# A change to a kernel

A Trainium2 kernel in Tile for eight cores. Each change is traced through the code before it is run; then its result is given, and at the end why.

## The inputs

From the reference program:

~~~python
D_MODEL = 2048
BATCH = 1
SEQ = 256
DEPTH = 1
HEAD_DIM = 128
N_HEAD_SLOTS = 8
DILATED_GROUPS = ((128, 1), (512, 4), (2048, 16))
N_GROUPS = len(DILATED_GROUPS)
ATTN_WIDTH = N_HEAD_SLOTS * HEAD_DIM
POOL_WINDOWS = (2, 4, 8, 16)
N_POOL_GROUPS = len(POOL_WINDOWS)
POOL_WIDTH = D_MODEL // 2
POOL_GROUP = POOL_WIDTH // N_POOL_GROUPS
N_BRANCHES = 2
SPLIT_SIZES = (N_GROUPS * ATTN_WIDTH,
               N_GROUPS * ATTN_WIDTH,
               N_GROUPS * ATTN_WIDTH,
               ATTN_WIDTH,
               POOL_WIDTH,
               POOL_WIDTH,
               N_BRANCHES * D_MODEL)
IN_WIDTH = sum(SPLIT_SIZES)
DEEPNORM_ALPHA = (2.0 * DEPTH) ** 0.25
DEEPNORM_BETA = (8.0 * DEPTH) ** -0.25
LN_EPS = 1e-5
NEG_INF = -1e30
kernel_name = "hybrid_dilated_attn_pool_gated_deepnorm"
_drawn_inputs = setup_float32
def setup_float32(seed: int = 0) -> dict:
    key = jax.random.key(0)
    ks = jax.random.split(key, 11)
    f32 = jnp.float32
    x = jax.random.normal(ks[0], (BATCH, SEQ, D_MODEL), f32)
    w_in = jax.random.normal(ks[1], (DEPTH, D_MODEL, IN_WIDTH), f32) * D_MODEL ** -0.5
    b_gate = jax.random.normal(ks[2], (DEPTH, N_BRANCHES * D_MODEL), f32) * 0.02
    w_pool = jax.random.normal(ks[3], (DEPTH, N_POOL_GROUPS, POOL_GROUP, POOL_GROUP), f32) * POOL_GROUP ** -0.5
    pool_scale = 1.0 + 0.02 * jax.random.normal(ks[4], (DEPTH, POOL_WIDTH), f32)
    w_proj_attn = jax.random.normal(ks[5], (DEPTH, ATTN_WIDTH, D_MODEL), f32) * ATTN_WIDTH ** -0.5 * DEEPNORM_BETA
    w_proj_pool = jax.random.normal(ks[6], (DEPTH, POOL_WIDTH, D_MODEL), f32) * POOL_WIDTH ** -0.5 * DEEPNORM_BETA
    w_out = jax.random.normal(ks[7], (DEPTH, D_MODEL, D_MODEL), f32) * D_MODEL ** -0.5 * DEEPNORM_BETA
    ln_gamma = 1.0 + 0.02 * jax.random.normal(ks[8], (DEPTH, D_MODEL), f32)
    ln_beta = 0.02 * jax.random.normal(ks[9], (DEPTH, D_MODEL), f32)
    return {"x": x, "w_in": w_in, "b_gate": b_gate, "w_pool": w_pool, "pool_scale": pool_scale,
            "w_proj_attn": w_proj_attn, "w_proj_pool": w_proj_pool, "w_out": w_out,
            "ln_gamma": ln_gamma, "ln_beta": ln_beta}
def setup_float32(seed=0):
    import zlib
    import numpy as np
    out = dict(_drawn_inputs(seed))
    spreads = {}
    factors = {'b_gate': 8.0,
     'pool_scale': 8.0,
     'w_proj_attn': 3.109,
     'ln_gamma': 2.862,
     'ln_beta': 2.783}
    for name, (base, spread) in spreads.items():
        noise = np.random.default_rng([zlib.crc32(name.encode()), seed]).standard_normal(out[name].shape)
        drawn = base * np.exp(spread * noise) if base else spread * noise
        out[name] = __import__('jax').numpy.asarray(drawn.astype(out[name].dtype))
    for name, factor in factors.items():
        out[name] = (out[name] * factor).astype(out[name].dtype)
    return out
def setup_inputs():
    return {k: jnp.asarray(v).astype(jnp.bfloat16) for k, v in setup_float32(0).items()}
~~~

## The kernel

This version passes the check below.

~~~python
import concourse.bass as bass
import concourse.tile as tile
from concourse import mybir
from concourse.libnrt import (
    TRN2_NUM_CORES_PER_NODE as NODE,
    PhysicalAddress,
    get_dma_mask_from_physical,
    logical_to_physical_core_id,
)
F32 = mybir.dt.float32
BF16 = mybir.dt.bfloat16
I32 = mybir.dt.int32
ACTF = mybir.ActivationFunctionType
ALU = mybir.AluOpType
AX = mybir.AxisListType
ET = mybir.EngineType
ALPHA = 2.0 ** 0.25
EPS = 1e-5
SCALE = 128.0 ** -0.5
ALLC = ("core_a", "core_b", "hbm")
def input_shard_spec():
    return {
        "w_pool": (None, ("core_a", "core_b"), None, "hbm"),
        "pool_scale": (None, ALLC),
        "w_proj_attn": (None, None, ALLC),
        "w_proj_pool": (None, None, ALLC),
        "w_out": (None, None, ALLC),
        "ln_gamma": (None, ALLC),
        "ln_beta": (None, ALLC),
    }
def kernel(tc, ins, outs):
    nc = tc.nc
    x, w_in, out = ins["x"], ins["w_in"], outs[0]
    wcol = w_in[0].rearrange("(k p) (n c) -> p k n c", p=128, c=256)
    with (
        tc.sbuf_pool(name="sb", bufs=1) as sb,
        tc.sbuf_pool(name="wp", bufs=4) as wp,
        tc.psum_pool(name="ps", bufs=1) as ps,
        tc.manual_schedule(engines={ET.PE, ET.SP, ET.Activation, ET.Pool, ET.DVE}),
    ):
        def S(shape, dt, name):
            return sb.tile(shape, dt, name=name)
        def P(shape, dt, tag, name):
            return ps.tile(shape, dt, name=name, tag=tag)
        mm = nc.tensor.matmul
        x_sb = [S([128, 2, 256], BF16, f"x{i}") for i in range(2)]
        xT = [S([128, 2, 256], BF16, f"xT{i}") for i in range(2)]
        xq = S([128, 128], BF16, "xq")
        xTq = S([128, 128], BF16, "xTq")
        every_q = S([128, 8, 128], BF16, "every_q")
        xo = S([128, 256], BF16, "xo")
        xTo = S([128, 256], BF16, "xTo")
        xTh = S([128, 256], BF16, "xTh")
        every_x = S([128, 8, 2, 128], BF16, "every_x")
        xres = S([128, 2, 256], BF16, "xres")
        wpool = S([128, 2, 128], BF16, "wpool")
        gam = S([128, 256], BF16, "gam")
        bet = S([128, 256], BF16, "bet")
        prm = S([128, 5], BF16, "prm")
        cmf = S([128, 2, 4, 256], BF16, "cmf")
        va = S([128, 2, 2, 128], BF16, "va")
        vb = S([128, 2, 128], BF16, "vb")
        uo = S([128, 2, 128], BF16, "uo")
        pks = S([128, 2, 256], BF16, "pks")
        every_ya = S([128, 8, 256], BF16, "every_ya")
        every_yp = S([128, 8, 256], BF16, "every_yp")
        every_m = [[S([128, 8, 128], BF16, f"every_m{j}{t}") for t in range(2)] for j in range(2)]
        every_st = [S([128, 8, 6], F32, f"every_st{t}") for t in range(2)]
        every_o = [[S([128, 2, 256], BF16, f"every_o{t}{d}") for d in range(4)] for t in range(2)]
        shared = [every_q, every_x, cmf, va, vb, uo, pks, every_ya, every_yp, *every_m[0], *every_m[1], *every_st, *every_o[0], *every_o[1]]
        ident = S([128, 128], BF16, "ident")
        ones = S([128, 512], BF16, "ones")
        nc.gpsimd.memset(ones[:], 1.0)
        nc.gpsimd.affine_select(ident[:], ones[:, 0:128], [[-1, 128]], ALU.is_equal, 0.0, base=0, channel_multiplier=1)
        def ld_x(eng, i):
            eng.dma_start(out=x_sb[i][:], in_=x[0, :, i * 256:(i + 1) * 256].rearrange("(t p) c -> p t c", p=128))
        def arms(engines):
            for arm in tc.SwitchCoreId(engines, n=4 * NODE):
                phys = [logical_to_physical_core_id(lg, arm.node_id_4 & 1, trn_type="TRN2") for lg in range(NODE)]
                lg = phys.index(arm.pa.phys)
                yield arm, phys, lg, lg % 8
        wdma = nc.sync.dma_start
        w0 = [wp.tile([128, 4, 2, 256] if i == 2 else [128, 2, 4, 256], BF16, name=("cm0", "cm1", "tm0", "cm2")[i], tag="w") for i in range(4)]
        ld_x(nc.sync, 0)
        for arm, phys, lg, rank in arms([ET.SP]):
            p_, h_ = divmod(rank, 2)
            c0, cz = h_ * 12 + p_, h_ * 8 + 36 + p_
            def static_cm(i, w):
                for kk in range(2):
                    wdma(out=w[:, kk, 0:3, :], in_=wcol[:, 2 * i + kk, c0:c0 + 9:4, :])
                wdma(out=w[:, :, 3, :], in_=wcol[:, 2 * i:2 * i + 2, cz, :])
            w = w0[0]
            wdma(out=w[:, 0, 0:3, :], in_=wcol[:, 0, c0:c0 + 9:4, :])
            wdma(out=w[:, :, 3, :], in_=wcol[:, 0:2, cz, :])
            ld_x(nc.sync, 1)
            wdma(out=xq[:], in_=x[0, h_ * 128:h_ * 128 + 128, 512 + p_ * 128:640 + p_ * 128])
            wdma(out=w[:, 1, 0:3, :], in_=wcol[:, 1, c0:c0 + 9:4, :])
            static_cm(1, w0[1])
            wdma(out=xo[:], in_=x[0, h_ * 128:h_ * 128 + 128, 1024 + p_ * 256:1280 + p_ * 256])
            t0_, dt_ = h_ * 8 + 24 + p_, h_ * 4 + 4
            for kk in range(4):
                wdma(out=w0[2][:, kk], in_=wcol[:, kk, t0_:t0_ + dt_ + 1:dt_, :])
            static_cm(2, w0[3])
        pid = nc.sync.partition_id()
        pair = pid // 2
        hb = pid % 2
        wt = dict(zip((("cm", 0), ("cm", 1), ("tm", 0), ("cm", 2)), w0))
        def ld_cm(i):
            w = wt["cm", i] = wp.tile([128, 2, 4, 256], BF16, name=f"cm{i}", tag="w")
            for kk in range(2):
                wdma(out=w[:, kk, 0:3, :], in_=wcol[:, 2 * i + kk, bass.ds(hb * 12 + pair, 3, step=4), :])
                if kk == 0:
                    wdma(out=w[:, :, 3, :], in_=wcol[:, 2 * i:2 * i + 2, bass.ds(hb * 8 + 36 + pair, 1), :].rearrange("p k n c -> p k (n c)"))
        def ld_tm(i):
            w = wt["tm", i] = wp.tile([128, 4, 2, 256], BF16, name=f"tm{i}", tag="w")
            wdma(out=w[:, :, 0, :], in_=wcol[:, 4 * i:4 * i + 4, bass.ds(hb * 8 + 24 + pair, 1), :].rearrange("p k n c -> p k (n c)"))
            wdma(out=w[:, :, 1, :], in_=wcol[:, 4 * i:4 * i + 4, bass.ds(hb * 12 + 28 + pair, 1), :].rearrange("p k n c -> p k (n c)"))
        def ld_g(i):
            w = wt["g", i] = wp.tile([128, 4, 2, 256], BF16, name=f"g{i}", tag="w")
            return [
                wdma(out=w[:, :, b, :], in_=wcol[:, 4 * i:4 * i + 4, bass.ds(pid + 48 + 8 * b, 1), :].rearrange("p k n c -> p k (n c)"))
                for b in range(2)]
        def ld_p(i):
            w = wt["p", i] = S([128, 8, 256], BF16, "p1") if i == 1 else wp.tile([128, 8, 256], BF16, name=f"p{i}", tag="w")
            src = (ins["w_proj_attn"][0], ins["w_proj_pool"][0], ins["w_out"][0, 0:1024], ins["w_out"][0, 1024:2048])[i]
            v = src.rearrange("(r p) d -> p r d", p=128)
            n = 4 if i < 2 else 2
            return [wdma(out=w[:, h:h + n, :], in_=v[:, h:h + n, :]) for h in range(0, 8, n)]
        def ld_small(i):
            if i == 0:
                for a in range(2):
                    wdma(out=wpool[:, a], in_=ins["w_pool"][0, 0, a * 128:(a + 1) * 128])
                for b in range(2):
                    wdma(out=prm[:, 2 * b:2 * b + 2],
                         in_=ins["b_gate"][0, b * 2048:(b + 1) * 2048].rearrange("(h j c) -> c h j", h=8, c=128)[:, bass.ds(pid, 1), :].rearrange("c h j -> c (h j)"))
                wdma(out=prm[:, 4:5], in_=ins["pool_scale"][0].rearrange("(c a) -> c a", a=1))
            elif i == 1:
                wdma(out=xres[:], in_=x[0].rearrange("(t p) (h c) -> p t h c", p=128, h=8)[:, :, bass.ds(pid, 1), :].rearrange("p t h c -> p t (h c)"))
            else:
                return [wdma(out=gam[:], in_=ins["ln_gamma"][0].partition_broadcast(128)),
                        wdma(out=bet[:], in_=ins["ln_beta"][0].partition_broadcast(128))]
        loads = [(ld_cm, i) for i in range(3, 8)] + [(ld_tm, i) for i in range(1, 4)] + [
            (ld_g, 0), (ld_g, 1), (ld_small, 0), (ld_g, 2), (ld_g, 3), (ld_p, 0), (ld_p, 1), (ld_p, 2), (ld_small, 1), (ld_p, 3)]
        def after(dmas, insts):
            for d in dmas:
                for i in insts:
                    tc.add_manual_dep(d.ins, i.ins.name, mybir.DependencyInfo(mybir.DependencyClass.Sync, mybir.DependencyReason.DATA),
                                      reason="keep the DMA queues free for an exchange")
        def load_next():
            nxt = loads.pop(0)
            dmas = nxt[0](*nxt[1:])
            if loads and loads[0][0] is ld_small:
                load_next()
            return dmas
        vpid = nc.vector.partition_id()
        Di = S([128, 256], I32, "Di")
        nc.gpsimd.iota(Di[:], [[-1, 256]], base=128, channel_multiplier=1)
        obi = S([128, 256], I32, "obi")
        nc.gpsimd.iota(obi[:], [[1, 256]], base=1, channel_multiplier=0)
        Bi = [S([128, 256], I32, f"Bi{b}") for b in range(2)]
        for b in range(2):
            nc.gpsimd.iota(Bi[b][:], [[1, 256]], base=-128 * b, channel_multiplier=-1)
        epst = S([128, 1], F32, "epst")
        nc.gpsimd.memset(epst[:], 4 * EPS)
        w4 = S([128, 4], F32, "w4")
        for g, w in enumerate((2, 4, 8, 16)):
            nc.gpsimd.memset(w4[:, g:g + 1], float(w))
        Df = S([128, 256], F32, "Df")
        mask = S([128, 3, 256], F32, "mask")
        ge = S([128, 256], F32, "ge")
        tmpi = S([128, 256], I32, "tmpi")
        tmpf = S([128, 256], F32, "tmpf")
        wv = S([128, 1], F32, "wv")
        rc = S([128, 256], F32, "rc")
        band = [S([128, 256], BF16, f"band{b}") for b in range(2)]
        Bf = S([128, 256], F32, "Bf")
        b1 = S([128, 256], F32, "b1")
        def const_a():
            nc.vector.tensor_copy(Df[:], Di[:])
            nc.vector.tensor_scalar(ge[:], Df[:], 0.0, None, ALU.is_ge)
            nc.vector.tensor_scalar(tmpf[:], Df[:], 128.0, None, ALU.is_le)
            nc.vector.tensor_tensor(mask[:, 0, :], ge[:], tmpf[:], ALU.mult)
        def const_b(g):
            nc.vector.tensor_scalar(tmpi[:], Di[:], (0, 3, 15)[g], None, ALU.bitwise_and)
            nc.vector.tensor_copy(tmpf[:], tmpi[:])
            nc.vector.scalar_tensor_tensor(mask[:, g, :], tmpf[:], 0.0, ge[:], ALU.is_equal, ALU.mult)
        def const_c():
            nc.vector.tensor_scalar(mask[:], mask[:], 1e30, -1e30, ALU.mult, ALU.add)
            nc.vector.tensor_copy(wv[:], w4[:, bass.ds(vpid // 2, 1)])
            nc.vector.tensor_copy(rc[:], obi[:])
            nc.vector.tensor_scalar(rc[:], rc[:], wv[:], None, ALU.min)
            nc.vector.reciprocal(rc[:], rc[:])
        def const_d(b):
            nc.vector.tensor_copy(Bf[:], Bi[b][:])
            nc.vector.tensor_scalar(b1[:], Bf[:], wv[:], None, ALU.is_lt)
            nc.vector.scalar_tensor_tensor(b1[:], Bf[:], 0.0, b1[:], ALU.is_ge, ALU.mult)
            nc.vector.tensor_tensor(b1[:], b1[:], rc[:], ALU.mult)
            nc.vector.scalar_tensor_tensor(band[b][:], Bf[:], 0.0, b1[:], ALU.is_equal, ALU.subtract)
        consts = [const_a, lambda: const_b(1), lambda: const_b(2), const_c, lambda: const_d(0), lambda: const_d(1)]
        with tc.collective(replica_groups=[list(range(8))], shared_outs=[t[:] for t in shared], sems=10) as cc:
            done = cc.sems[9]
            sent, sources = [], []
            def bcast(dst, src, k):
                inc = cc.remote_dma_broadcast_einops(dst, src, remote_sem=cc.sems[k], repeat="R p f -> S p R f", local_sem=done)
                sent.append(nc.gpsimd.remote_dma_broadcast_local_sem_inc)
                sources.append(src)
                cc.wait_inc(cc.sems[k], inc, acquire=[dst])
            def pair_exchange(k, plan, acquire):
                for arm in tc.SwitchCoreId([ET.Pool], n=4 * NODE):
                    phys = [logical_to_physical_core_id(lg, arm.node_id_4 & 1, trn_type="TRN2") for lg in range(NODE)]
                    lg = phys.index(arm.pa.phys)
                    moves = plan(lg % 2)
                    trs, used = [], 0
                    for to_mate, n, src, dst in moves:
                        pd = phys[lg ^ 1] if to_mate else phys[lg]
                        engines = ((1 << n) - 1) << used
                        used += n
                        assert get_dma_mask_from_physical(arm.pa.phys, pd) & engines == engines
                        pa = PhysicalAddress.from_phys(pd)
                        trs.append(bass.RemoteDMATransfer(
                            dma_engine_mask=engines, srcs=[src],
                            dsts=[bass.Dst(dst, rid=pa.rid, pnc=pa.pnc, write_sem=cc.sems[k].sem)],
                            alu_op=bass.HOSTGEN_ALU_COPY))
                    cc.remote_dma_fused(trs, local_sem=done)
                sent.append(16)
                sources.extend(src for _, _, src, _ in moves)
                cc.wait_inc(cc.sems[k], 16, acquire=acquire)
            px1 = P([128, 256], BF16, "b3", "px1k")
            pcm = [P([128, 2, 256], F32, f"b{s}", f"pcm{s}") for s in range(4)]
            po2 = [P([128, 256], F32, f"b{6 + t}", f"pout{t}") for t in range(2)]
            def xpose(i):
                px = P([128, 2, 256], BF16, "b5", f"px{i}")
                for kk in range(2):
                    for t in range(2):
                        nc.tensor.transpose(px[:, kk, t * 128:(t + 1) * 128], x_sb[i][:, t, kk * 128:(kk + 1) * 128], ident[:])
                nc.vector.tensor_copy(xT[i][:], px[:])
            px0 = [P([128, 128], BF16, f"b{4 + t}", f"px0{t}") for t in range(2)]
            def xpose0(kk, t, dst):
                nc.tensor.transpose(dst, x_sb[0][:, t, kk * 128:(kk + 1) * 128], ident[:])
            def xTk(k):
                if k < 4:
                    return xT[k // 2][:, k % 2, :]
                if k < 8:
                    return every_q[:, 2 * (k - 4):2 * (k - 4) + 2, :].rearrange("p a b -> p (a b)")
                p, kk = divmod(k - 8, 2)
                return every_x[:, 2 * p:2 * p + 2, kk, :]
            def xTt(k, t):
                return every_x[:, k // 2 * 2 - 8 + t, k % 2, :] if k >= 8 else xTk(k)[:, t * 128:(t + 1) * 128]
            def qshare():
                pxq = P([128, 128], BF16, "b4", "pxq")
                nc.tensor.transpose(pxq[:], xq[:], ident[:])
                nc.scalar.copy(xTq[:], pxq[:])
                bcast(every_q[:], xTq[:], 0)
            def xshare():
                pxo = P([128, 256], BF16, "b4", "pxo")
                for kk in range(2):
                    nc.tensor.transpose(pxo[:, kk * 128:(kk + 1) * 128], xo[:, kk * 128:(kk + 1) * 128], ident[:])
                nc.vector.tensor_copy(xTh[:], pxo[:])
            def xsend(mm_op):
                after([nc.vector.tensor_copy(xTo[:], xTh[:])], [mm_op])
                bcast(every_x[:].rearrange("p r k t -> p r (k t)"), xTo[:], 1)
            def run_consts(n):
                for _ in range(min(n, len(consts))):
                    consts.pop(0)()
            def warm(t, stop):
                mm(po2[t][:], ones[:, 0:128], ones[:, 0:256], start=True, stop=stop)
            for i in range(8):
                warm(i % 2, i < 6)
            nc.scalar.preload_act_table(ACTF.Exp)
            for t in range(2):
                xpose0(0, t, px0[t][:])
                (nc.scalar.copy if t else nc.vector.tensor_copy)(xT[0][:, 0, t * 128:(t + 1) * 128], px0[t][:])
            for t in range(2):
                xpose0(1, t, px1[:, t * 128:(t + 1) * 128])
            nc.vector.tensor_copy(xT[0][:, 1, :], px1[:])
            ptm = [P([128, 2, 2, 128], F32, f"b{4 + t}", f"ptm{t}") for t in range(2)]
            def tm_mm(i, ks=range(4)):
                for kk in ks:
                    k = 4 * i + kk
                    for t in range(2):
                        op = mm(ptm[t][:].rearrange("p a b c -> p (a b c)"), xTt(k, t),
                           wt["tm", i][:, kk].rearrange("p a b -> p (a b)"), start=(k == 0), stop=(k == 15))
                return op
            for i in range(8):
                for kk in range(2):
                    if i == 0 and kk == 1:
                        qshare()
                        xpose(1)
                    if i == 1 and kk == 1:
                        xshare()
                    if i == 0 and kk == 0:
                        for t in range(2):
                            for s in range(4):
                                for h in range(2):
                                    mm(pcm[s][:, h, t * 128:(t + 1) * 128], w0[0][:, 0, s, h * 128:(h + 1) * 128], xT[0][:, 0, t * 128:(t + 1) * 128],
                                       start=(t == 0 and h == 0), stop=False)
                        continue
                    for s in range(4):
                        for h in range(2):
                            mm(pcm[s][:, h, :], wt["cm", i][:, kk, s, h * 128:(h + 1) * 128], xTk(2 * i + kk),
                               start=False, stop=(i == 7 and kk == 1 and h == 1))
                run_consts(1)
                if i < 7:
                    load_next()
                if i == 1:
                    xsend(tm_mm(0))
                    load_next()
            cms = S([128, 2, 4, 256], BF16, "cms")
            after(load_next(), [(nc.vector.tensor_copy if s % 2 == 0 else nc.scalar.copy)(cms[:, :, s, :], pcm[s][:]) for s in range(4)])
            pair_exchange(2, lambda h: [
                (True, 8, cms[:, 1 - h].rearrange("p a b -> p (a b)"), cmf[:, h].rearrange("p a b -> p (a b)")),
                (False, 8, cms[:, h].rearrange("p a b -> p (a b)"), cmf[:, h].rearrange("p a b -> p (a b)")),
            ], [cmf[:]])
            tm_mm(1)
            load_next()
            tm_mm(2, range(0, 2))
            s0 = P([128, 3, 128], F32, "b2", "s0")
            for g in range(3):
                mm(s0[:, g, :], cmf[:, 0, g, 0:128], cmf[:, 1, g, 0:128], start=(g == 0), stop=(g == 2))
            s1a = P([128, 2, 256], F32, "b3", "s1a")
            s1b = P([128, 256], F32, "b1", "s1b")
            for g in range(3):
                mm(s1a[:, g, :] if g < 2 else s1b[:], cmf[:, 0, g, 128:256], cmf[:, 1, g, :], start=(g != 1), stop=(g != 0))
            tm_mm(2, range(2, 4))
            load_next()
            tm_mm(3)
            sm1 = S([128, 3, 256], F32, "sm1")
            sm0 = S([128, 3, 128], F32, "sm0")
            mx = S([128, 2], F32, "mx")
            e0 = S([128, 3, 128], BF16, "e0")
            e1 = S([128, 3, 256], BF16, "e1")
            den = S([128, 2], F32, "den")
            rden = S([128, 2], F32, "rden")
            nc.vector.scalar_tensor_tensor(sm0[:], s0[:], SCALE, mask[:, :, 128:256], ALU.mult, ALU.add)
            nc.vector.tensor_reduce(mx[:, 0:1], sm0[:], AX.XY, ALU.max, negate=True)
            nc.scalar.activation(e0[:], sm0[:], ACTF.Exp, bias=mx[:, 0:1], accum_out=den[:, 0:1])
            nc.vector.scalar_tensor_tensor(sm1[:, 0:2, :], s1a[:], SCALE, mask[:, 0:2, :], ALU.mult, ALU.add)
            nc.vector.scalar_tensor_tensor(sm1[:, 2, :], s1b[:], SCALE, mask[:, 2, :], ALU.mult, ALU.add)
            nc.vector.tensor_reduce(mx[:, 1:2], sm1[:], AX.XY, ALU.max, negate=True)
            nc.scalar.activation(e1[:], sm1[:], ACTF.Exp, bias=mx[:, 1:2], accum_out=den[:, 1:2])
            nc.vector.reciprocal(rden[:, 0:1], den[:, 0:1])
            nc.vector.tensor_scalar(e0[:], e0[:], rden[:, 0:1], None, ALU.mult)
            tms = [S([128, 2, 2, 128], BF16, f"tms{i}") for i in range(2)]
            tms_copies = [(nc.vector.tensor_copy if t == 0 else nc.scalar.copy)(tms[i][:, :, t, :], ptm[t][:, i]) for i in range(2) for t in range(2)]
            after(load_next()[1:], tms_copies[2:])
            def flat(ap):
                return ap.rearrange("p a b -> p (a b)")
            def plan_tm(h):
                moves = []
                for m in (True, False):
                    for i, dst in enumerate((va[:, 1], uo[:]) if h else (va[:, 0], vb[:])):
                        moves.append((m, 4, flat(tms[i][:, 1 - h if m else h]), flat(dst)))
                return moves
            pair_exchange(3, plan_tm, [va[:], vb[:], uo[:]])
            nc.vector.reciprocal(rden[:, 1:2], den[:, 1:2])
            nc.vector.tensor_scalar(e1[:], e1[:], rden[:, 1:2], None, ALU.mult)
            tz = S([128, 2, 256], F32, "tz")
            nc.scalar.activation(tz[:], cmf[:, :, 3, :], ACTF.Tanh, scale=0.5)
            sz = S([128, 2, 256], F32, "sz")
            nc.vector.scalar_tensor_tensor(sz[:], tz[:], 1.0, cmf[:, :, 3, :], ALU.add, ALU.mult)
            pg = [P([128, 2, 256], F32, f"b{j}", f"pg{j}") for j in range(2)]
            last_load = []
            def gate_mm(ks):
                for k in ks:
                    if k in (4, 10, 12):
                        last_load[:] = load_next()
                    for j in range(2):
                        for b in range(2):
                            mm(pg[j][:, b, :], wt["g", k // 4][:, k % 4, b, j * 128:(j + 1) * 128], xTk(k),
                               start=(k == 0 and b == 0), stop=(k == 15 and b == 1))
            gate_mm(range(0, 4))
            pt0 = P([128, 3, 256], BF16, "b2", "pt0")
            pt1 = P([128, 3, 128], BF16, "b3", "pt1")
            for g in range(3):
                nc.tensor.transpose(pt0[:, g, 0:128], e0[:, g, :], ident[:])
            for g in range(3):
                nc.tensor.transpose(pt0[:, g, 128:256], e1[:, g, 0:128], ident[:])
                nc.tensor.transpose(pt1[:, g, :], e1[:, g, 128:256], ident[:])
            at0 = S([128, 3, 256], BF16, "at0")
            at1 = S([128, 3, 128], BF16, "at1")
            nc.vector.tensor_copy(at0[:], pt0[:])
            nc.scalar.copy(at1[:], pt1[:])
            hprm = S([128, 5], F32, "hprm")
            nc.vector.tensor_scalar(hprm[:], prm[:], 0.5, None, ALU.mult)
            gate_mm(range(4, 6))
            pp = P([128, 256], F32, "b4", "pp")
            mm(pp[:, 0:128], uo[:, 0, :], band[0][:, 0:128], start=True, stop=False)
            mm(pp[:, 128:256], uo[:, 1, :], band[1][:, 128:256], start=False, stop=False)
            mm(pp[:, 128:144], uo[:, 0, :], band[0][:, 128:144], start=False, stop=True)
            pk = S([128, 256], BF16, "pk")
            pk_op = nc.scalar.mul(pk[:], pp[:], -1.0)
            pair_exchange(8, lambda h: [(m, 8, pk[:], pks[:, h]) for m in (True, False)], [pks[:]])
            after(load_next(), [pk_op])
            po = P([128, 256], F32, "b5", "po")
            vs = (va[:, 0], vb[:], va[:, 1])
            for g in range(3):
                mm(po[:], vs[g][:, 0, :], at0[:, g, :], start=(g == 0), stop=False)
            for g in range(3):
                mm(po[:, 128:256], vs[g][:, 1, :], at1[:, g, :], start=False, stop=(g == 2))
            ya = S([128, 256], BF16, "ya")
            nc.vector.scalar_tensor_tensor(ya[:], po[:], 0.5, sz[:, 0, :], ALU.mult, ALU.mult)
            bcast(every_ya[:], ya[:], 4)
            gate_mm(range(6, 10))
            py = P([128, 256], F32, "b2", "py")
            for a in range(2):
                mm(py[:], wpool[:, a, :], pks[:, a, :], start=(a == 0), stop=(a == 1))
            yp = S([128, 256], BF16, "yp")
            yp_op = nc.vector.scalar_tensor_tensor(yp[:], py[:], hprm[:, 4:5], sz[:, 1, :], ALU.mult, ALU.mult)
            bcast(every_yp[:], yp[:], 5)
            gate_mm(range(10, 12))
            after(last_load, [yp_op])
            gate_mm(range(12, 16))
            assert not loads
            tg = [S([128, 2, 256], F32, f"tg{j}") for j in range(2)]
            for j in range(2):
                for b in range(2):
                    nc.scalar.activation(tg[j][:, b, :], pg[j][:, b, :], ACTF.Tanh, bias=hprm[:, 2 * b + j:2 * b + j + 1], scale=0.5)
            nc.scalar.preload_act_table(ACTF.Abs_reciprocal_sqrt)
            pa = [[P([128, 128], F32, (("b5", "b4"), ("b0", "b5"))[t][j], f"pa{j}{t}") for t in range(2)] for j in range(2)]
            pb = [[P([128, 128], F32, (("b3", "b2"), ("b1", "b3"))[t][j], f"pb{j}{t}") for t in range(2)] for j in range(2)]
            ma = [[S([128, 128], F32, f"ma{j}{t}") for t in range(2)] for j in range(2)]
            mb = [[S([128, 128], F32, f"mb{j}{t}") for t in range(2)] for j in range(2)]
            mg = [[S([128, 128], BF16, f"mg{j}{t}") for t in range(2)] for j in range(2)]
            for t in range(2):
                nc.scalar.mul(po2[t][:], xres[:, t, :], 2 * ALPHA)
            for t in range(2):
                tk = slice(t * 128, (t + 1) * 128)
                for j in range(2):
                    for r in range(8):
                        mm(pa[j][t][:], wt["p", 0][:, r, j * 128:(j + 1) * 128], every_ya[:, r, tk], start=(r == 0), stop=(r == 7))
                    nc.vector.scalar_tensor_tensor(ma[j][t][:], tg[j][:, 0, tk], 1.0, pa[j][t][:], ALU.add, ALU.mult)
                    for r in range(8):
                        mm(pb[j][t][:], wt["p", 1][:, r, j * 128:(j + 1) * 128], every_yp[:, r, tk], start=(r == 0), stop=(r == 7))
                    nc.vector.scalar_tensor_tensor(mb[j][t][:], tg[j][:, 1, tk], 1.0, pb[j][t][:], ALU.add, ALU.mult)
                    mg_op = nc.vector.tensor_tensor(mg[j][t][:], mb[j][t][:], ma[j][t][:], ALU.add)
                    if t == j == 0:
                        after(last_load[2:], [mg_op])
                    bcast(every_m[j][t][:], mg[j][t][:], (0, 1, 6, 7)[2 * t + j])
            after(ld_small(2), [mg_op])
            y = [S([128, 256], F32, f"y{t}") for t in range(2)]
            st6 = [S([128, 6], F32, f"st6{t}") for t in range(2)]
            mv = [S([128, 2], F32, f"mv{t}") for t in range(2)]
            rs = [S([128, 1], F32, f"rs{t}") for t in range(2)]
            yb = [S([128, 256], BF16, f"yb{t}") for t in range(2)]
            for t in range(2):
                for j in range(2):
                    for r in range(8):
                        row = 2 * r + j
                        mm(po2[t][:], every_m[j][t][:, r, :], wt["p", 2 + row // 8][:, row % 8, :],
                           start=False, stop=(j == 1 and r == 7))
            seen = [S([128, 1], F32, f"seen{t}") for t in range(2)]
            def stats(t):
                nc.vector.bn_stats(st6[t][:], po2[t][:])
                bcast(every_st[t][:], st6[t][:], 4 + 4 * t)
            def see_stats(t):
                nc.vector.tensor_copy(seen[t][:], st6[t][:, 0:1])
            def aggr(t):
                nc.vector.bn_aggr(mv[t][:], every_st[t][:].rearrange("p a b -> p (a b)"))
                nc.scalar.activation(rs[t][:], mv[t][:, 1:2], ACTF.Abs_reciprocal_sqrt, bias=epst[:])
            def center(t):
                nc.vector.scalar_tensor_tensor(y[t][:], po2[t][:], mv[t][:, 0:1], gam[:], ALU.subtract, ALU.mult)
            def see_rs(t):
                nc.vector.tensor_copy(seen[t][:], rs[t][:])
            def finish(t, cols=slice(0, 256)):
                dst = every_o[t][0][:, 0, cols] if rank == 0 else yb[t][:, cols]
                nc.vector.scalar_tensor_tensor(dst, y[t][:, cols], rs[t][:], bet[:, cols], ALU.mult, ALU.add)
            pieces = ((slice(0, 112), slice(112, 256)), (slice(0, 64), slice(64, 256)))
            for arm, phys, lg, rank in arms([ET.Pool, ET.DVE, ET.Activation]):
                pd = phys[lg - rank]
                d, r = divmod(rank, 2)
                pa_ = PhysicalAddress.from_phys(pd)
                def send(t, cols=slice(0, 256)):
                    if rank == 0:
                        return
                    cc.remote_dma_fused([bass.RemoteDMATransfer(
                        dma_engine_mask=get_dma_mask_from_physical(arm.pa.phys, pd), srcs=[yb[t][:, cols]],
                        dsts=[bass.Dst(every_o[t][d][:, r, cols], rid=pa_.rid, pnc=pa_.pnc, write_sem=cc.sems[4 * t + d].sem)],
                        alu_op=bass.HOSTGEN_ALU_COPY)], local_sem=done)
                    mine.append(bin(get_dma_mask_from_physical(arm.pa.phys, pd)).count("1"))
                    mine_from.append(yb[t][:, cols])
                n_sent, n_sources, mine, mine_from = len(sent), len(sources), [], []
                stats(0)
                see_stats(0)
                aggr(0)
                center(0)
                see_rs(0)
                finish(0, pieces[0][0])
                send(0, pieces[0][0])
                stats(1)
                finish(0, pieces[0][1])
                send(0, pieces[0][1])
                see_stats(1)
                aggr(1)
                center(1)
                see_rs(1)
                for cols in pieces[1]:
                    finish(1, cols)
                    send(1, cols)
                cc.wait_inc(done, sum(sent) + sum(mine), acquire_for_writing=sources + mine_from, block_collective=True)
                del sent[n_sent:], sources[n_sources:]
                if rank == 0:
                    for t in range(2):
                        for dd in range(4):
                            total = sum(bin(get_dma_mask_from_physical(phys[lg + 2 * dd + i], pd)).count("1") for i in range(2) if dd or i)
                            cc.wait_inc(cc.sems[4 * t + dd], 2 * total, acquire=[every_o[t][dd][:]])
            for arm in tc.SwitchCoreId([ET.SP, ET.Pool], n=4 * NODE):
                phys = [logical_to_physical_core_id(lg, arm.node_id_4 & 1, trn_type="TRN2") for lg in range(NODE)]
                if phys.index(arm.pa.phys) % 8 == 0:
                    for t in range(2):
                        for d in (0, 2, 1, 3):
                            (nc.gpsimd if d == 1 else nc.sync).dma_start(
                                out=out[0, t * 128:(t + 1) * 128, d * 512:(d + 1) * 512],
                                in_=every_o[t][d][:].rearrange("p a b -> p (a b)"))
~~~

## The check

Each version is built for the chip and then run in the instruction-level simulator with its race detector on. The run must end, and the outputs must be finite and agree with the reference within bounds. A version can fail by a data race, a semaphore race, a deadlock, NaN or inf, wrong values, a read of memory that it has not written, or a refusal by the build. The simulator fills memory that was never written with NaN and refuses most reads of bytes that still belong to an earlier tile. Tile gives a tile its slot at its first write; tiles of one tag take their slots in the order in which the code first writes them, while other ready work may be reordered; a deadlock over slots is found when the kernel is built. The race detector takes semaphore waits and drains, with what follows from them, as order. Queue order serves between TensorE's matmuls and transposes, except in the row-tile case below; on another engine it does not order a compute instruction's write after an earlier compute instruction's read, whatever the distance. It also counts as data races, when nothing orders them, two engines on one PSUM bank and 32-partition quadrant, reads included; two matmuls from different row tiles of one tiling mode into one bank and quadrant; and two Pool instructions in which different Q7 cores both read or both write the same 16 partitions, the cores being counted from each operand's start partition. A wait on an engine's compute instruction covers its earlier compute instructions. Most reads of SBUF or PSUM bytes last written under another tensor's name are refused, padding included.

## Change 1, to the kernel above

~~~diff
--- before.py
+++ after.py
@@ -97,9 +97,9 @@
             wdma(out=w[:, 1, 0:3, :], in_=wcol[:, 1, c0:c0 + 9:4, :])
             static_cm(1, w0[1])
             wdma(out=xo[:], in_=x[0, h_ * 128:h_ * 128 + 128, 1024 + p_ * 256:1280 + p_ * 256])
-            t0_, dt_ = h_ * 8 + 24 + p_, h_ * 4 + 4
-            for kk in range(4):
-                wdma(out=w0[2][:, kk], in_=wcol[:, kk, t0_:t0_ + dt_ + 1:dt_, :])
+            for kk in (0, 2):
+                for b, n in enumerate((h_ * 4 + 28 + p_, h_ * 16 + 24 + p_)):
+                    wdma(out=w0[2][:, kk:kk + 2, b, :], in_=wcol[:, kk:kk + 2, n, :])
             static_cm(2, w0[3])
         pid = nc.sync.partition_id()
         pair = pid // 2
@@ -113,8 +113,8 @@
                     wdma(out=w[:, :, 3, :], in_=wcol[:, 2 * i:2 * i + 2, bass.ds(hb * 8 + 36 + pair, 1), :].rearrange("p k n c -> p k (n c)"))
         def ld_tm(i):
             w = wt["tm", i] = wp.tile([128, 4, 2, 256], BF16, name=f"tm{i}", tag="w")
-            wdma(out=w[:, :, 0, :], in_=wcol[:, 4 * i:4 * i + 4, bass.ds(hb * 8 + 24 + pair, 1), :].rearrange("p k n c -> p k (n c)"))
-            wdma(out=w[:, :, 1, :], in_=wcol[:, 4 * i:4 * i + 4, bass.ds(hb * 12 + 28 + pair, 1), :].rearrange("p k n c -> p k (n c)"))
+            wdma(out=w[:, :, 0, :], in_=wcol[:, 4 * i:4 * i + 4, bass.ds(hb * 4 + 28 + pair, 1), :].rearrange("p k n c -> p k (n c)"))
+            wdma(out=w[:, :, 1, :], in_=wcol[:, 4 * i:4 * i + 4, bass.ds(hb * 16 + 24 + pair, 1), :].rearrange("p k n c -> p k (n c)"))
         def ld_g(i):
             w = wt["g", i] = wp.tile([128, 4, 2, 256], BF16, name=f"g{i}", tag="w")
             return [
@@ -153,8 +153,11 @@
                 load_next()
             return dmas
         vpid = nc.vector.partition_id()
-        Di = S([128, 256], I32, "Di")
-        nc.gpsimd.iota(Di[:], [[-1, 256]], base=128, channel_multiplier=1)
+        Di = [S([128, 256], I32, f"Di{b}") for b in range(2)]
+        for b in range(2):
+            nc.gpsimd.iota(Di[b][:], [[-1, 256]], base=b, channel_multiplier=2)
+        Ei = S([128, 128], I32, "Ei")
+        nc.gpsimd.iota(Ei[:], [[-1, 128]], base=0, channel_multiplier=1)
         obi = S([128, 256], I32, "obi")
         nc.gpsimd.iota(obi[:], [[1, 256]], base=1, channel_multiplier=0)
         Bi = [S([128, 256], I32, f"Bi{b}") for b in range(2)]
@@ -166,25 +169,28 @@
         for g, w in enumerate((2, 4, 8, 16)):
             nc.gpsimd.memset(w4[:, g:g + 1], float(w))
         Df = S([128, 256], F32, "Df")
-        mask = S([128, 3, 256], F32, "mask")
+        mask = S([128, 2, 512], F32, "mask")
         ge = S([128, 256], F32, "ge")
-        tmpi = S([128, 256], I32, "tmpi")
+        tmpi = S([128, 128], I32, "tmpi")
         tmpf = S([128, 256], F32, "tmpf")
         wv = S([128, 1], F32, "wv")
         rc = S([128, 256], F32, "rc")
         band = [S([128, 256], BF16, f"band{b}") for b in range(2)]
         Bf = S([128, 256], F32, "Bf")
         b1 = S([128, 256], F32, "b1")
-        def const_a():
-            nc.vector.tensor_copy(Df[:], Di[:])
-            nc.vector.tensor_scalar(ge[:], Df[:], 0.0, None, ALU.is_ge)
+        def const_a(b):
+            nc.vector.tensor_copy(Df[:], Di[b][:])
             nc.vector.tensor_scalar(tmpf[:], Df[:], 128.0, None, ALU.is_le)
-            nc.vector.tensor_tensor(mask[:, 0, :], ge[:], tmpf[:], ALU.mult)
-        def const_b(g):
-            nc.vector.tensor_scalar(tmpi[:], Di[:], (0, 3, 15)[g], None, ALU.bitwise_and)
-            nc.vector.tensor_copy(tmpf[:], tmpi[:])
-            nc.vector.scalar_tensor_tensor(mask[:, g, :], tmpf[:], 0.0, ge[:], ALU.is_equal, ALU.mult)
+            nc.vector.scalar_tensor_tensor(mask[:, b, 0:256], Df[:], 0.0, tmpf[:], ALU.is_ge, ALU.mult)
+        def const_b():
+            nc.vector.tensor_copy(Df[:, 0:128], Ei[:])
+            nc.vector.tensor_scalar(ge[:, 0:128], Df[:, 0:128], 0.0, None, ALU.is_ge)
+            for g in (1, 2):
+                nc.vector.tensor_scalar(tmpi[:], Ei[:], (0, 1, 7)[g], None, ALU.bitwise_and)
+                nc.vector.tensor_copy(tmpf[:, 0:128], tmpi[:])
+                nc.vector.scalar_tensor_tensor(mask[:, 0, 128 + g * 128:256 + g * 128], tmpf[:, 0:128], 0.0, ge[:, 0:128], ALU.is_equal, ALU.mult)
         def const_c():
+            nc.vector.tensor_copy(mask[:, 1, 256:512], mask[:, 0, 256:512])
             nc.vector.tensor_scalar(mask[:], mask[:], 1e30, -1e30, ALU.mult, ALU.add)
             nc.vector.tensor_copy(wv[:], w4[:, bass.ds(vpid // 2, 1)])
             nc.vector.tensor_copy(rc[:], obi[:])
@@ -196,7 +202,7 @@
             nc.vector.scalar_tensor_tensor(b1[:], Bf[:], 0.0, b1[:], ALU.is_ge, ALU.mult)
             nc.vector.tensor_tensor(b1[:], b1[:], rc[:], ALU.mult)
             nc.vector.scalar_tensor_tensor(band[b][:], Bf[:], 0.0, b1[:], ALU.is_equal, ALU.subtract)
-        consts = [const_a, lambda: const_b(1), lambda: const_b(2), const_c, lambda: const_d(0), lambda: const_d(1)]
+        consts = [lambda: const_a(0), lambda: const_a(1), const_b, const_c, lambda: const_d(0), lambda: const_d(1)]
         with tc.collective(replica_groups=[list(range(8))], shared_outs=[t[:] for t in shared], sems=10) as cc:
             done = cc.sems[9]
             sent, sources = [], []
@@ -246,6 +252,13 @@
                 return every_x[:, 2 * p:2 * p + 2, kk, :]
             def xTt(k, t):
                 return every_x[:, k // 2 * 2 - 8 + t, k % 2, :] if k >= 8 else xTk(k)[:, t * 128:(t + 1) * 128]
+            def xTpar(k, par):
+                if k < 4:
+                    return xT[k // 2][:, k % 2, par::2]
+                if k < 8:
+                    return every_q[:, 2 * (k - 4):2 * (k - 4) + 2, par::2]
+                p, kk = divmod(k - 8, 2)
+                return every_x[:, 2 * p:2 * p + 2, kk, par::2]
             def qshare():
                 pxq = P([128, 128], BF16, "b4", "pxq")
                 nc.tensor.transpose(pxq[:], xq[:], ident[:])
@@ -278,8 +291,9 @@
                 for kk in ks:
                     k = 4 * i + kk
                     for t in range(2):
-                        op = mm(ptm[t][:].rearrange("p a b c -> p (a b c)"), xTt(k, t),
-                           wt["tm", i][:, kk].rearrange("p a b -> p (a b)"), start=(k == 0), stop=(k == 15))
+                        for b, xt in enumerate((xTpar(k, t), xTt(k, t))):
+                            op = mm(ptm[t][:, b].rearrange("p a b -> p (a b)"), xt, wt["tm", i][:, kk, b],
+                                    start=(k == 0 and b == 0), stop=(k == 15 and b == 1))
                 return op
             for i in range(8):
                 for kk in range(2):
@@ -306,7 +320,11 @@
                     xsend(tm_mm(0))
                     load_next()
             cms = S([128, 2, 4, 256], BF16, "cms")
-            after(load_next(), [(nc.vector.tensor_copy if s % 2 == 0 else nc.scalar.copy)(cms[:, :, s, :], pcm[s][:]) for s in range(4)])
+            def by_parity(ap):
+                return ap.rearrange("p a (i b) -> p a b i", b=2)
+            after(load_next(), [(nc.vector.tensor_copy if s % 2 == 0 else nc.scalar.copy)(
+                cms[:, :, s, :].rearrange("p a (b i) -> p a b i", b=2) if s in (1, 2) else cms[:, :, s, :],
+                by_parity(pcm[s][:]) if s in (1, 2) else pcm[s][:]) for s in range(4)])
             pair_exchange(2, lambda h: [
                 (True, 8, cms[:, 1 - h].rearrange("p a b -> p (a b)"), cmf[:, h].rearrange("p a b -> p (a b)")),
                 (False, 8, cms[:, h].rearrange("p a b -> p (a b)"), cmf[:, h].rearrange("p a b -> p (a b)")),
@@ -314,32 +332,30 @@
             tm_mm(1)
             load_next()
             tm_mm(2, range(0, 2))
-            s0 = P([128, 3, 128], F32, "b2", "s0")
-            for g in range(3):
-                mm(s0[:, g, :], cmf[:, 0, g, 0:128], cmf[:, 1, g, 0:128], start=(g == 0), stop=(g == 2))
-            s1a = P([128, 2, 256], F32, "b3", "s1a")
-            s1b = P([128, 256], F32, "b1", "s1b")
-            for g in range(3):
-                mm(s1a[:, g, :] if g < 2 else s1b[:], cmf[:, 0, g, 128:256], cmf[:, 1, g, :], start=(g != 1), stop=(g != 0))
+            sc = [P([128, 512], F32, f"b{2 + par}", f"sc{par}") for par in range(2)]
+            for par in range(2):
+                mm(sc[par][:, 0:256], cmf[:, 0, 0, par::2], cmf[:, 1, 0, :], start=True, stop=False)
+                for g in (1, 2):
+                    own = slice(par * 128, par * 128 + 128)
+                    mm(sc[par][:, 128 + g * 128:256 + g * 128], cmf[:, 0, g, own], cmf[:, 1, g, own], start=False, stop=(g == 2))
             tm_mm(2, range(2, 4))
             load_next()
             tm_mm(3)
-            sm1 = S([128, 3, 256], F32, "sm1")
-            sm0 = S([128, 3, 128], F32, "sm0")
+            sm = [S([128, 512], F32, f"sm{par}") for par in range(2)]
             mx = S([128, 2], F32, "mx")
-            e0 = S([128, 3, 128], BF16, "e0")
-            e1 = S([128, 3, 256], BF16, "e1")
+            e = [S([128, 512], BF16, f"e{par}") for par in range(2)]
             den = S([128, 2], F32, "den")
             rden = S([128, 2], F32, "rden")
-            nc.vector.scalar_tensor_tensor(sm0[:], s0[:], SCALE, mask[:, :, 128:256], ALU.mult, ALU.add)
-            nc.vector.tensor_reduce(mx[:, 0:1], sm0[:], AX.XY, ALU.max, negate=True)
-            nc.scalar.activation(e0[:], sm0[:], ACTF.Exp, bias=mx[:, 0:1], accum_out=den[:, 0:1])
-            nc.vector.scalar_tensor_tensor(sm1[:, 0:2, :], s1a[:], SCALE, mask[:, 0:2, :], ALU.mult, ALU.add)
-            nc.vector.scalar_tensor_tensor(sm1[:, 2, :], s1b[:], SCALE, mask[:, 2, :], ALU.mult, ALU.add)
-            nc.vector.tensor_reduce(mx[:, 1:2], sm1[:], AX.XY, ALU.max, negate=True)
-            nc.scalar.activation(e1[:], sm1[:], ACTF.Exp, bias=mx[:, 1:2], accum_out=den[:, 1:2])
-            nc.vector.reciprocal(rden[:, 0:1], den[:, 0:1])
-            nc.vector.tensor_scalar(e0[:], e0[:], rden[:, 0:1], None, ALU.mult)
+            def softmax(par):
+                nc.vector.scalar_tensor_tensor(sm[par][:], sc[par][:], SCALE, mask[:, par, :], ALU.mult, ALU.add)
+                nc.vector.tensor_reduce(mx[:, par:par + 1], sm[par][:], AX.X, ALU.max, negate=True)
+                nc.scalar.activation(e[par][:], sm[par][:], ACTF.Exp, bias=mx[:, par:par + 1], accum_out=den[:, par:par + 1])
+            def normalize(par):
+                nc.vector.reciprocal(rden[:, par:par + 1], den[:, par:par + 1])
+                nc.vector.tensor_scalar(e[par][:], e[par][:], rden[:, par:par + 1], None, ALU.mult)
+            softmax(0)
+            softmax(1)
+            normalize(0)
             tms = [S([128, 2, 2, 128], BF16, f"tms{i}") for i in range(2)]
             tms_copies = [(nc.vector.tensor_copy if t == 0 else nc.scalar.copy)(tms[i][:, :, t, :], ptm[t][:, i]) for i in range(2) for t in range(2)]
             after(load_next()[1:], tms_copies[2:])
@@ -352,8 +368,7 @@
                         moves.append((m, 4, flat(tms[i][:, 1 - h if m else h]), flat(dst)))
                 return moves
             pair_exchange(3, plan_tm, [va[:], vb[:], uo[:]])
-            nc.vector.reciprocal(rden[:, 1:2], den[:, 1:2])
-            nc.vector.tensor_scalar(e1[:], e1[:], rden[:, 1:2], None, ALU.mult)
+            normalize(1)
             tz = S([128, 2, 256], F32, "tz")
             nc.scalar.activation(tz[:], cmf[:, :, 3, :], ACTF.Tanh, scale=0.5)
             sz = S([128, 2, 256], F32, "sz")
@@ -369,17 +384,14 @@
                             mm(pg[j][:, b, :], wt["g", k // 4][:, k % 4, b, j * 128:(j + 1) * 128], xTk(k),
                                start=(k == 0 and b == 0), stop=(k == 15 and b == 1))
             gate_mm(range(0, 4))
-            pt0 = P([128, 3, 256], BF16, "b2", "pt0")
-            pt1 = P([128, 3, 128], BF16, "b3", "pt1")
-            for g in range(3):
-                nc.tensor.transpose(pt0[:, g, 0:128], e0[:, g, :], ident[:])
-            for g in range(3):
-                nc.tensor.transpose(pt0[:, g, 128:256], e1[:, g, 0:128], ident[:])
-                nc.tensor.transpose(pt1[:, g, :], e1[:, g, 128:256], ident[:])
-            at0 = S([128, 3, 256], BF16, "at0")
-            at1 = S([128, 3, 128], BF16, "at1")
-            nc.vector.tensor_copy(at0[:], pt0[:])
-            nc.scalar.copy(at1[:], pt1[:])
+            pt = [P([128, 448], BF16, f"b{2 + par}", f"pt{par}") for par in range(2)]
+            at = S([128, 2, 448], BF16, "at")
+            for par in range(2):
+                nc.tensor.transpose(pt[par][:, 0:128], e[par][:, 0:128], ident[:])
+                nc.tensor.transpose(pt[par][:, 128:192], e[par][64:128, 128:256], ident[64:128, 64:128])
+                for g in (1, 2):
+                    nc.tensor.transpose(pt[par][:, 64 + g * 128:192 + g * 128], e[par][:, 128 + g * 128:256 + g * 128], ident[:])
+                (nc.scalar.copy if par else nc.vector.tensor_copy)(at[:, par, :], pt[par][:])
             hprm = S([128, 5], F32, "hprm")
             nc.vector.tensor_scalar(hprm[:], prm[:], 0.5, None, ALU.mult)
             gate_mm(range(4, 6))
@@ -392,13 +404,17 @@
             pair_exchange(8, lambda h: [(m, 8, pk[:], pks[:, h]) for m in (True, False)], [pks[:]])
             after(load_next(), [pk_op])
             po = P([128, 256], F32, "b5", "po")
-            vs = (va[:, 0], vb[:], va[:, 1])
-            for g in range(3):
-                mm(po[:], vs[g][:, 0, :], at0[:, g, :], start=(g == 0), stop=False)
-            for g in range(3):
-                mm(po[:, 128:256], vs[g][:, 1, :], at1[:, g, :], start=False, stop=(g == 2))
+            pov = po[:].rearrange("p (b i) -> p b i", b=2)
+            mm(pov, vb[:, 0, :], at[:, :, 0:128], start=True, stop=False)
+            mm(pov[:, :, 64:128], vb[:, 1, :], at[:, :, 128:192], start=False, stop=False)
+            for g in (1, 2):
+                for par in range(2):
+                    mm(po[:, par * 128:par * 128 + 128], va[:, g - 1, par, :], at[:, par, 64 + g * 128:192 + g * 128],
+                       start=False, stop=(g == 2 and par == 1))
             ya = S([128, 256], BF16, "ya")
-            nc.vector.scalar_tensor_tensor(ya[:], po[:], 0.5, sz[:, 0, :], ALU.mult, ALU.mult)
+            def in_order(ap):
+                return ap.rearrange("p (i b) -> p b i", b=2)
+            nc.vector.scalar_tensor_tensor(in_order(ya[:]), pov, 0.5, in_order(sz[:, 0, :]), ALU.mult, ALU.mult)
             bcast(every_ya[:], ya[:], 4)
             gate_mm(range(6, 10))
             py = P([128, 256], F32, "b2", "py")
~~~

### Trace

1. The hunks in the diff's order.
 - Static `tm0` load: `w0[2]`, two-`kk` pieces, new column blocks `n`.
 - `ld_tm`: the same column blocks through `bass.ds`.
 - Constants: `Di` becomes two tiles, `Ei` is new, `mask` is [128,2,512], `tmpi` is narrower, and `const_a`, `const_b`, `const_c` and the `consts` list change.
 - `xTpar` is new; `tm_mm` runs two 256-column matmuls per `t` into `ptm[t]` (b4, b5).
 - `cms` copies for `s` 1 and 2 are reordered by parity.
 - Scores: `sc0` and `sc1` in b2 and b3 replace `s0`, `s1a` and `s1b` (b2, b3, b1).
 - `softmax` and `normalize` work on `sm`, `e`, `mx`, `den`.
 - Transposes: `pt` in b2 and b3, `at` in SBUF, one of them with 64 input partitions.
 - `po` matmuls and the `ya` write go through strided views.

2. Column blocks. The split gives q blocks 0–11, k 12–23, v 24–35, z 36–39, u 40–43, pool gate 44–47. Does each exchange destination still get the right block? Slot b=0 is `hb * 4 + 28 + pair`: 28+p for h=0 (v group 1) and 32+p for h=1 (v group 2). Slot b=1 is `hb * 16 + 24 + pair`: 24+p (v group 0) and 40+p (u). `plan_tm` sends `tms[0]` to `va[:, 0]` or `va[:, 1]`, and `tms[1]` to `vb` or `uo`. So `va` holds groups 1 and 2, and `vb` holds group 0. The last `po` loop uses `va[:, g - 1, ...]`, the first two matmuls `vb`. The static form has the same numbers, and `kk` 0 and 2 with width two cover all four slices.

3. Does `xTpar` name the right tokens? For k=0 it is `xT[0][:, 0, par::2]`, 128 columns, tokens 2i+par. For k=4 it is `every_q[:, 0:2, par::2]`, [128,2,64]: token 128a+2j+par = 2(64a+j)+par. For k=15 (p=3, kk=1) it is `every_x[:, 6:8, 1, par::2]`, the same order. All are 128 stationary columns, the last kind with steps 256 and 2. The skill page on SBUF says that an operand is a start address with step/count pairs after the partition, so such a pattern can be encoded. Each buffer was already read for the same k.

4. `ptm[t]`: b=0 covers fp32 columns 0–255, b=1 256–511. The single start is at k=0, b=0; does b=1 then add to old data? As the Trainium skill states for PSUM, a first matmul clears the bits of the whole bank in its quadrants, so b=1 at k=0 overwrites and later k add. The final stop is k=15, b=1. Rows of `ptm[t][:, 0]` are parity tokens, rows of `ptm[t][:, 1]` natural tokens; `tms[i][:, :, t, :]` takes both unchanged. `uo` therefore stays natural, as the pool bands need.

5. Masks. `Di[b]` is b+2p−j, query 2p+b minus key j. `const_a(b)` yields D≥0 times D≤128 in `mask[:, b, 0:256]`. `Ei` is p−j; for equal parity D=2·Ei, so D&3=0 is Ei&1=0 and D&15=0 is Ei&7=0. Unequal parity never meets either rule, so dropping those keys loses only zeros. `const_b` writes columns 256–383 and 384–511 of parity 0, and `const_c` copies them to parity 1. All 1024 columns are written before the in-place `tensor_scalar`. The six entries run at i=0 to 5; `softmax` comes after i=7.

6. `cms` copies: `by_parity` maps token 2i+b to [b,i], and the output puts it at 128b+i. Element counts agree, 2×2×128, three free dims. Only groups 1 and 2 are reordered; group 0 and z (s=3) remain natural. Writes go to SBUF, so the narrow PSUM write rule does not apply.

7. Scores, par=0: the first matmul covers columns 0–255 with start, then g=1 covers 256–383 and g=2 384–511, both without start onto cleared bits. 512 fp32 is exactly one bank. Query `cmf[:, 0, 0, par::2]` and mask row agree. b2 and b3 were `pcm2` and `pcm3`, emptied by the `cms` copies, on which the exchange feeding `cmf` depends. Bank b1 now passes from `pcm1` straight to `pg1`, whose matmul Tile orders after the copy of `pcm1`.

8. Softmax: `sc` is the only PSUM input of each `scalar_tensor_tensor`, the mask being SBUF. A row has 512 entries and the reduce on X spans them. The diagonal is always allowed, so the maximum is finite, the masked entries become zero and `den` is positive. `normalize` writes all of `e[par]` before the transposes.

9. The 64-partition transpose: `e[par][64:128, 128:256]` with `ident[64:128, 64:128]` gives [128,64], queries i=64–127, keys 128–255. Queries with i<64 are tokens below 128, which have no such keys. Both operands start at partition 64. Is it a row-tile race with the full-height transposes into the same bank? The stated race is between different row tiles of one tiling mode; here the only 64-row tile is at row 64, and the neighbours use the full array, so no two such tiles exist. The outputs are disjoint columns. Pieces 0–127, 128–191, 192–319, 320–447 have even lengths at 4-byte-aligned starts, as the page on PSUM demands of a 2-byte transpose. `sc` readers precede these writes by dependency.

10. `at[:, 0]` is filled by VectorE from b2, `at[:, 1]` by ScalarE from b3: separate banks, separate bytes. `po`: the start matmul spans both parities (N=256), then `pov[:, :, 64:128]` adds keys 128–255 for late queries, then groups 1 and 2 add per parity with `at` columns 192–319 and 320–447. All 256 columns are set by the first.

11. `ya`: `in_order` maps [b,i] to 2i+b for both `ya` and `sz`, matching `pov`. The bytes of `ya` are all written before `bcast`. Local storage per partition grows: `mask` 1024, `Di` 1024, `Ei` 512, `tmpi` −512, `sm` −512, `e` −256, `at` −512, in all 768 bytes, a small growth. Semaphore counts and exchange sizes are untouched.

12. The algebra, banks and first writes all close. The riskiest new accesses are the half-height transpose, closed by `ident[64:128, 64:128]` and the lone row tile, and the two-step stationary pattern of `every_x`, legal as an encoding though the Trainium skill does not describe it for weights. The forecast is a pass, with a builder refusal or a row-tile complaint as what remains.

Verdict before the run: it passes the check (chance of passing: 82 in 100).

### Result

The version was refused by the build.

~~~text
AssertionError: matmul: the stationary operand (lhsT) lowers to [[2048, 128], [256, 2], [2, 64]], which must be a [K, M] pattern with exactly one free dimension (got 3 dims including the partition dim); slice or rearrange lhsT so its free dims merge (the compiler back end: "RHS AP can only have one free dimension")
~~~

## Trying a fix

The message refuses a stationary operand lowered to `[[2048, 128], [256, 2], [2, 64]]`. A partition row of 2048 elements is `every_x`, [128, 8, 2, 128]; step 256 with count 2 walks ranks `2 * p` and `2 * p + 1`, and step 2 with count 64 is `par::2`. This is the last return of `xTpar`, reached by `tm_mm` for k from 8. Step 3 of the trace checked that this can be encoded, but the builder allows weights one free dimension. `every_q` has steps 128 and 2, and 64 times 2 is 128, so it merges. A repair can put all 256 tokens of a k side by side. Each rank now loads all tokens of 128 columns, at 1024 + rank * 128, instead of one token half of 256 columns. The broadcast then leaves k = 8 + rank contiguous, with transposes and exchange size unchanged. This avoids copies, new space and split matmuls.

~~~diff
--- before.py
+++ after.py
@@ -97,5 +97,6 @@
             wdma(out=w[:, 1, 0:3, :], in_=wcol[:, 1, c0:c0 + 9:4, :])
             static_cm(1, w0[1])
-            wdma(out=xo[:], in_=x[0, h_ * 128:h_ * 128 + 128, 1024 + p_ * 256:1280 + p_ * 256])
+            wdma(out=xo[:].rearrange("p (t c) -> p t c", t=2),
+                 in_=x[0, :, 1024 + rank * 128:1152 + rank * 128].rearrange("(t p) c -> p t c", p=128))
             for kk in (0, 2):
                 for b, n in enumerate((h_ * 4 + 28 + p_, h_ * 16 + 24 + p_)):
@@ -249,15 +250,9 @@
                 if k < 8:
                     return every_q[:, 2 * (k - 4):2 * (k - 4) + 2, :].rearrange("p a b -> p (a b)")
-                p, kk = divmod(k - 8, 2)
-                return every_x[:, 2 * p:2 * p + 2, kk, :]
+                return every_x[:, k - 8, :, :].rearrange("p a b -> p (a b)")
             def xTt(k, t):
-                return every_x[:, k // 2 * 2 - 8 + t, k % 2, :] if k >= 8 else xTk(k)[:, t * 128:(t + 1) * 128]
+                return xTk(k)[:, t * 128:(t + 1) * 128]
             def xTpar(k, par):
-                if k < 4:
-                    return xT[k // 2][:, k % 2, par::2]
-                if k < 8:
-                    return every_q[:, 2 * (k - 4):2 * (k - 4) + 2, par::2]
-                p, kk = divmod(k - 8, 2)
-                return every_x[:, 2 * p:2 * p + 2, kk, par::2]
+                return xTk(k)[:, par::2]
             def qshare():
                 pxq = P([128, 128], BF16, "b4", "pxq")
~~~

Every `xTpar` is now one free dimension of step 2 and count 128, and `xTk` and `xTt` read the same values as before. The `xo` load keeps its byte count and takes the form of `ld_x`; the broadcast still sends 256 columns into `every_x`. The remaining risk is what the refusal hid: the half-height transpose, the strided views of `po` and `ya`, and the new score banks. None shows a fault on tracing, so a pass is likely. Chance of passing: 80 in 100.

The patched version passed the check.

The run confirms that the builder accepts the stationary operands and that everything behind the refusal passes; the patched version was not run on a chip. The patch cures the fault for the check and keeps all of the change, with no added order. It gives up the 512-byte rows of the `xo` load, now 256 bytes each and twice as many. `cmf[:, 0, 0, par::2]` already has one free dimension; no other place needs mending.

## Why change 1 failed

In a matmul without `perf_mode=DoubleRow`, as all are here, the stationary operand must lower to the partition dimension and exactly one free dimension; the rule comes from the builder's message. Before the change `xTt` gave the weights one row of `every_x` at a time, `every_x[:, k // 2 * 2 - 8 + t, k % 2, :]`, while the view over two rows, `xTk(k)`, stood only on the moving side.

On a chip. The build refuses this version, so no program exists and nothing reaches a chip.

The trace in hindsight. Step 3 reached the right access, "the last kind with steps 256 and 2", and closed it with "such a pattern can be encoded". It took the general start-and-steps form of an operand as enough for weights, where the builder asks for more.

The passing code offered a hint, not proof: its printed stationary operands have one free dimension after merging. "Each buffer was already read for the same k" is true, but it does not say in which role. "The same order" is right for tokens, yet it put `every_q`, which merges, together with `every_x`, which did not.

Step 12 named this pattern as a remaining risk and still forecast a pass. The half-height transpose, which it named beside it, did pass in the patched version. That version also shows that the order of storage was open to choice: with all tokens of a column block side by side, the parity slice needs one step.

To carry over. When a change gives a matmul a new sliced or strided stationary operand, write out its steps and counts and check that the free dimensions merge into one (outer step equal to inner step times inner count); a view accepted as the moving operand does not settle it.
